# A change to a kernel

A Trainium2 kernel in Tile. Each change is traced through the code before it is run; then its result is given, and at the end why.

## The inputs

From the reference program:

~~~python
D_MODEL = 1024
BATCH = 1
SEQ = 512
DEPTH = 1
CHUNK = 64
N_META = 16
QBLK = 128
SB_HEADS = 8
SB_HEAD_DIM = D_MODEL // SB_HEADS
DF_HEADS = 8
DF_HEAD_DIM = D_MODEL // (2 * DF_HEADS)
SB_W = SB_HEADS * SB_HEAD_DIM
DF_QK_W = DF_HEADS * 2 * DF_HEAD_DIM
DF_V_W = DF_HEADS * 2 * DF_HEAD_DIM
IN_W = 3 * SB_W + 2 * DF_QK_W + DF_V_W
D_FF = -(-(8 * D_MODEL) // (3 * 256)) * 256
EPS = 1e-6
kernel_name = 'hybrid_stickbreak_diffattn_block'
_drawn_inputs = setup_inputs
def setup_inputs(seed: int = 0) -> dict:
    key = jax.random.key(seed)
    ks = jax.random.split(key, 20)
    f32 = jnp.float32
    nrm = lambda k, shape, scale: (jax.random.normal(k, shape, f32) * scale)
    gain = lambda k, shape: 1.0 + 0.05 * jax.random.normal(k, shape, f32)
    return {
        'x': jax.random.normal(ks[0], (BATCH, SEQ, D_MODEL), f32),
        'meta': nrm(ks[1], (N_META, D_MODEL), 1.0),
        'norm_mix_g': gain(ks[2], (DEPTH, D_MODEL)),
        'w_in': nrm(ks[3], (DEPTH, D_MODEL, IN_W), D_MODEL ** -0.5),
        'w_gate': nrm(ks[4], (DEPTH, D_MODEL, 2 * D_MODEL), D_MODEL ** -0.5),
        'b_gate': nrm(ks[5], (DEPTH, 2 * D_MODEL), 0.1),
        'lam_q1': nrm(ks[6], (DEPTH, DF_HEAD_DIM), 0.1),
        'lam_k1': nrm(ks[7], (DEPTH, DF_HEAD_DIM), 0.1),
        'lam_q2': nrm(ks[8], (DEPTH, DF_HEAD_DIM), 0.1),
        'lam_k2': nrm(ks[9], (DEPTH, DF_HEAD_DIM), 0.1),
        'subln_g': gain(ks[10], (DEPTH, 2 * DF_HEAD_DIM)),
        'w_br_sb': nrm(ks[11], (DEPTH, SB_W, D_MODEL), SB_W ** -0.5),
        'w_br_df': nrm(ks[12], (DEPTH, DF_V_W, D_MODEL), DF_V_W ** -0.5),
        'w_out': nrm(ks[13], (DEPTH, D_MODEL, D_MODEL), D_MODEL ** -0.5),
        'norm_ffn_g': gain(ks[14], (DEPTH, D_MODEL)),
        'w_ffn_gate': nrm(ks[15], (DEPTH, D_MODEL, D_FF), D_MODEL ** -0.5),
        'w_ffn_up': nrm(ks[16], (DEPTH, D_MODEL, D_FF), D_MODEL ** -0.5),
        'w_ffn_down': nrm(ks[17], (DEPTH, D_FF, D_MODEL), D_FF ** -0.5),
        'norm_final_g': gain(ks[18], (D_MODEL,)),
    }
def setup_inputs(seed=0):
    import zlib
    import numpy as np
    out = dict(_drawn_inputs(seed))
    spreads = {}
    factors = {'lam_q1': 172.336, 'lam_k2': 200.0, 'lam_k1': 8.0}
    for name, (base, spread) in spreads.items():
        noise = np.random.default_rng([zlib.crc32(name.encode()), seed]).standard_normal(out[name].shape)
        drawn = base * np.exp(spread * noise) if base else spread * noise
        out[name] = __import__('jax').numpy.asarray(drawn.astype(out[name].dtype))
    for name, factor in factors.items():
        out[name] = (out[name] * factor).astype(out[name].dtype)
    return out
~~~

## The kernel

This version passes the check below. Parts that the changes do not touch are left out, as marked.

~~~python
import math
from contextlib import ExitStack
import concourse.bass as bass
import concourse.tile as tile
from concourse import mybir
from concourse.masks import make_identity
from concourse._compat import with_exitstack
F32 = mybir.dt.float32
F32R = mybir.dt.float32r
BF16 = mybir.dt.bfloat16
AF = mybir.ActivationFunctionType
ALU = mybir.AluOpType
AX = mybir.AxisListType
P = 128
D = 1024
SEQ = 512
NM = 16
L = NM + SEQ
KT = D // P
# ... lines 20 to 22 left out
NQ = SEQ // P
DFF = 2816
NFF = DFF // P
# ... lines 26 to 36 left out
def block_kernel(ctx: ExitStack, tc: tile.TileContext, x, meta, norm_mix_g, w_in, w_gate, b_gate,
# ... lines 38 to 44 left out
    wpool = ctx.enter_context(tc.tile_pool(name="wpool", bufs=4))
    xtp = ctx.enter_context(tc.tile_pool(name="xtp", bufs=1))
    small = ctx.enter_context(tc.tile_pool(name="small", bufs=4))
    ps_z = ctx.enter_context(tc.tile_pool(name="ps_z", bufs=2, space=PSUM))
    ps_mm = ctx.enter_context(tc.tile_pool(name="ps_mm", bufs=4, space=PSUM))
    def mm_tile():
        return ps_mm.tile([P, 512], F32, tag="mm", name="mm")
    def tr_tile():
        return ps_mm.tile([P, 512], F32, tag="mm", name="tr")
# ... lines 54 to 60 left out
    def split(hi, lo, src, lo_eng=None, hi_copy=None, after=None):
        cast["last"] = (hi_copy or nc.scalar.copy)(hi, src)
# ... lines 63 to 69 left out
    def cols(key, view, c0):
        stream.append((key, view, c0, P, 0, KT))
    def rows(key, view, c0, k0):
        stream.append((key, view, c0, 512, k0, k0 + 2))
# ... lines 74 to 98 left out
    OUT = (("a11", "b11", 0), ("s1", "t1", 2), ("s2", "t2", 0), ("s4", "b22", 2), ("s3", "t3", 0), ("a12", "b21", 1),
           ("a22", "t4", 0))
    out_at = {"a11": (0, 0), "a12": (4, 0), "a21": (0, 512), "a22": (4, 512)}
    for w, _, _ in OUT:
        for k0 in (0, 2):
# ... lines 104 to 108 left out
    for f in range(NFF):
        cols(("fg", f), w_fg, f * P)
        cols(("fu", f), w_fu, f * P)
    NK = NFF // 2
    DK = range(0, NK, 2)
    w_sum = {(n, k0): sums_dram.tile([P, 2, 512], F32, name=f"d{n}_{k0}") for n in ("s1", "s2", "s3", "s4") for k0 in DK}
    raw_at = {"a11": (0, 0), "a12": (NK, 0), "a21": (0, 512), "a22": (NK, 512)}
    DOWN = (("a11", "b11", 0), ("a12", "b21", 1), ("s1", "t1", 2), ("s2", "t2", 0), ("s4", "b22", 2), ("s3", "t3", 0),
            ("a22", "t4", 0))
    for w, _, _ in DOWN:
        for k0 in DK:
            if w in raw_at:
                k, c0 = raw_at[w]
                stream.append((("down", w, k0), w_fd, c0, 512, k + k0, k + min(k0 + 2, NK)))
            else:
                stream.append((("down", w, k0), w_sum[w, k0], 0, 512, 0, min(2, NK - k0)))
# ... lines 125 to 128 left out
    def sum_jobs(raw, kept, ks):
        return [lambda to=to, of=of, k0=k0, i=i: summed_in(kept(to, k0), (raw if of[0] == "a" else kept)(of, k0), i > 3)
                for i, (to, of) in enumerate((("s1", "a21"), ("s2", "a11"), ("s3", "a21"), ("s4", "a12"),
                                              ("s1", "a22"), ("s3", "a11"), ("s2", "s1"), ("s4", "s2")))
# ... lines 133 to 154 left out
    def stage_one():
# ... lines 156 to 158 left out
        key, view, c0, cw, k0, k1 = stream[n]
# ... lines 160 to 172 left out
                st = wpool.tile([P, 1024 // cw, cw], F32, tag="wst", bufs=3, name="wst")[:, 0:k1 - k0]
            else:
                st = fpools["slots"][:, slot, 0:k1 - k0]
        staged.append(st)
# ... lines 177 to 183 left out
        k, _, _, cw, k0, k1 = stream[n]
        loaded[k] = tuple(wpool.tile([P, 1024 // cw, cw], F32R, tag=t, name=t)[:, 0:k1 - k0] for t in ("wh", "wl"))
        return loaded[k]
    def generic(n):
        wh, wl = parts(n)
        split(wh, wl, staged[n], nc.gpsimd if n < 3 else None, after="qy" if n == first_down else None)
# ... lines 190 to 192 left out
        return tuple(wpool.tile([P, KT, P], F32R, tag=t, name=t) for t in ("wh", "wl"))
    def c1(f, g, u, pool, bufs):
        wh, wl = chunk()
# ... lines 196 to 203 left out
        wh, wl = chunk()
# ... lines 205 to 207 left out
    def c3(f, g, u, pool, bufs):
        nc.vector.tensor_tensor(u[:, K1], g[:, K1], u[:, K1], op=ALU.add)
        wh, wl = chunk()
        split(wh, wl, u)
        ops[f, "s3"], ops[f, "a22"] = (wh[:, K1], wl[:, K1]), (wh[:, K2], wl[:, K2])
# ... lines 213 to 215 left out
        wh, wl = chunk()
# ... lines 217 to 219 left out
    for n in range(START, first_ffn):
# ... lines 221 to 224 left out
        for fn in fns:
            prep_at[key if fn is generic else (fn, key[0:2])] = len(prep)
            prep.append((fn, n if fn is generic else key[0:2]))
# ... lines 228 to 239 left out
        at = at_of[key]
# ... lines 241 to 253 left out
        (wh, wl), (ah, al) = w, act
        mm3(ps, [(wh[:, k], wl[:, k], ah[:, k, tok], al[:, k, tok]) for k in range(*ks)], ks[0] == 0, ks[1] == KT)
    def halves(key, act, tok, evac, by_token=False):
        cell = {}
        def piece(hf):
            if hf == 0:
                cell["ps"] = mm_tile()
            cs = slice(hf * 256, (hf + 1) * 256)
            proj(cell["ps"][:, cs], weights(key), act, slice(tok.start + cs.start, tok.start + cs.stop))
# ... lines 263 to 275 left out
    xtp.tile([P, 48], F32, name="pad_x")
    xT_h = xtp.tile([P, KT, XP], F32R, tag="xT_h", name="xT_h")
    xT_l = xtp.tile([P, KT, XP], F32R, tag="xT_l", name="xT_l")
# ... lines 279 to 282 left out
    y_part = {n: [ydram.tile([P, SEQ], F32, name=f"{n}_{f}") for f in range(KT)] for n in ("y_sb", "y_df")}
    mid = ExitStack()
    opool = mid.enter_context(tc.tile_pool(name="opool", bufs=2))
    def gate_tile(br):
        return opool.tile([P, XP], F32, tag=f"sg{br}", name="sg")[:, 0:SEQ]
# ... lines 288 to 312 left out
        nc.vector.tensor_scalar(v, ss, scale, EPS if more is None else more, op0=ALU.mult, op1=ALU.add)
# ... lines 314 to 328 left out
    ALL = slice(0, SEQ)
    att = ExitStack()
    ap_ = att.enter_context(tc.tile_pool(name="att", bufs=1))
# ... lines 332 to 346 left out
    def product(f, w, t, ps, start):
        (wh, wl), (th, tl) = ops[f, w], t
        mm3(ps, [(wh[:, k], wl[:, k], th[:, k], tl[:, k]) for k in range(4)], start, True, True)
    H1, H2 = slice(0, HL), slice(HL, L)
    xsum = {}
    def seven_units(f, vT, k_neg):
# ... lines 353 to 355 left out
        def run(w, t, i, start):
            prepare(prep_at[{"a": c1, "s": c2}[w[0]] if w in ("a11", "a12", "s1", "s2") else c4 if w == "s4" else c3, f] + READY)
            product(f, w, xsum[t], e[i], start)
        def u1():
# ... lines 360 to 363 left out
            with tc.high_priority(offset=EVAC):
                nc.scalar.copy(qq[0][:, 0], e[0])
                nc.vector.tensor_tensor(vT[:, H1], e[1], qq[0][:, 0], op=ALU.add)
        def u2():
            run("s2", "t2", 0, False)
            with tc.high_priority(offset=EVAC):
                nc.scalar.copy(qq[0][:, 1], e[0])
            run("s1", "t1", 2, True)
        def u3():
            run("s3", "t3", 0, False)
            with tc.high_priority(offset=EVAC):
                nc.scalar.copy(qq[1][:, 0], e[0])
                nc.vector.scalar_tensor_tensor(qq[1][:, 1], e[2], -1.0, qq[1][:, 0], op0=ALU.mult, op1=ALU.subtract)
                k_neg(qq[1][:, 1], H2, 1.0)
        def u4():
            run("a22", "t4", 0, False)
# ... lines 380 to 391 left out
    def sum_units():
# ... lines 393 to 395 left out
        for i, n in enumerate(("t1", "t2", "t3", "t4")):
# ... lines 397 to 399 left out
        def steps(ks):
            f = {n: opool.tile([P, 2, HL], F32, tag=f"sg{i % 2}", name="f_" + n) for i, n in enumerate(("t1", "t2", "t3", "t4"))}
# ... lines 402 to 416 left out
            def s2():
                whole("t4", "b21")
                nc.vector.tensor_tensor(f["t4"], f["t2"], f["t4"], op=sub)
                cut("t2", -1.0)
                for n in ("t1", "t3", "t4"):
# ... lines 422 to 424 left out
    def v_units(key, d):
        vT = d["vT"] = ap_.tile([P, L], F32, tag="vT", bufs=1, name="vT")
        def turn():
# ... lines 428 to 434 left out
            nc.scalar.copy(vh, pv[:, 0:3])
            nc.vector.tensor_tensor(vl, pv[:, 0:3], vh.bitcast(F32), op=ALU.subtract)
            nc.scalar.copy(vf[:, 0], pt[:, 3 * P:4 * P])
            nc.scalar.copy(v_s.rearrange("p (t q) -> p t q", q=32)[:, :, 32 - NM:32],
                           vT[:, NM:L].rearrange("p (t q) -> p t q", q=P)[:, :, P - NM:P])
            nc.tensor.transpose(p5[:, 0:P], v_s, ident)
            nc.scalar.copy(vf[:, 1], p5[:, 0:P])
            d["v"] = (vf, vh, vl)
        return kv_units(key, lambda ps, s: nc.scalar.copy(vT[:, s], ps)), turn
    def attn_out(blocks, d, lo_rows):
# ... lines 445 to 449 left out
        def turned():
# ... lines 451 to 456 left out
            for j, pt in enumerate(banks):
                n = 512 - j * P
                c = slice(off[j], off[j] + n)
                nc.scalar.copy(a_h[:, c], pt[:, 0:n])
                nc.vector.tensor_tensor(a_l[:, c], pt[:, 0:n], a_h[:, c].bitcast(F32), op=ALU.subtract)
            nc.scalar.copy(a_f, z1[:, 1, 0:P])
# ... lines 463 to 478 left out
    def sb_units(h):
        d = {}
        qh = ap_.tile([P, SEQ], F32R, tag="qh", name="qh")
        ql = ap_.tile([P, SEQ], F32R, tag="ql", name="ql")
# ... lines 483 to 494 left out
    def sb_head(h, d, o_h, o_l):
# ... lines 496 to 507 left out
        for z, n in ((zA, 416), (zB, HL)):
# ... lines 509 to 521 left out
            res.append(sf)
# ... lines 523 to 528 left out
        nc.scalar.copy(o_h, ps)
        nc.vector.tensor_tensor(o_l, ps, o_h.bitcast(F32), op=ALU.subtract)
    def df_units(h):
        d = {}
        hs = (slice(0, 64), slice(64, 128))
        if h % 2:
            both = opool.tile([P, 4 * L + 2 * SEQ], F32R, tag="y_df", name="dqk", bufs=1)
            q = [both[:, 4 * L + c * SEQ:4 * L + (c + 1) * SEQ] for c in range(2)]
            k = [both[:, 2 * c * L:2 * (c + 1) * L].rearrange("p (a l) -> p a l", a=2) for c in range(2)]
        else:
            q = [ap_.tile([P, SEQ], F32R, tag=("qh", "ql")[c], name=f"dq{c}") for c in range(2)]
# ... lines 540 to 558 left out
    def df_head(h, d, o_h, o_l):
# ... lines 560 to 614 left out
        of = ap_.tile([P, SEQ], F32, tag="of", name="of")
        sq = ap_.tile([P, SEQ], F32, tag="sq", name="sq")
        sqh = ap_.tile([P, SEQ], F32R, tag="a_h", name="sqh")
        sql = ap_.tile([P, SEQ], F32R, tag="a_l", name="sql")
        nc.scalar.copy(of, ps)
        eng = nc.gpsimd if h < NH - 1 else nc.vector
        eng.tensor_tensor(sq, of, of, op=ALU.mult)
        split(sqh, sql, sq, lo_eng=eng)
        def norm():
# ... lines 624 to 629 left out
            nc.vector.tensor_tensor(of, of, sq, op=ALU.mult)
            nc.scalar.activation(o_h, of, AF.Copy, scale=g_sub)
            nc.vector.scalar_tensor_tensor(o_l, of, g_sub, o_h.bitcast(F32), op0=ALU.mult, op1=ALU.subtract)
        late.append(norm)
    def y_units(name, i, o):
        def unit(fs):
            wh, wl = weights((name, i))
            for f in fs:
                ps = mm_tile()
                cs = slice(f % 4 * P, (f % 4 + 1) * P)
                mm3(ps, [(wh[:, k, cs], wl[:, k, cs], o[0][:, k], o[1][:, k]) for k in range(2)])
                if y_out:
                    ys = y_out[0][:, y_count[0] % KT]
                elif y_count[0] % 2:
                    ys = ap_.tile([P, SEQ], F32, tag="ys", bufs=2, name="ys")
# ... lines 645 to 647 left out
                nc.scalar.copy(ys, ps)
# ... lines 649 to 658 left out
    g_part = [ydram.tile([P, SEQ], F32, name=f"g_{br}") for br in range(2)]
# ... lines 660 to 700 left out
    def warm_up(n, to=ps_w, w=512):
        for i in range(n):
            nc.tensor.matmul(to[:, 0:w], lhsT=warm_w[i % 2], rhs=warm[:, 0:w], start=True, stop=True)
# ... lines 704 to 710 left out
    def squares(t, a, on_act):
        if a == 0:
            sums[t] = [small.tile([P, 1], F32, tag=f"ss{i}", name="ss", bufs=2) for i in range(2)]
        half, to = xs[:, t, a * 512:(a + 1) * 512], sums[t][a]
        if on_act:
            nc.scalar.activation(junk[0], half, AF.Square, accum_out=to)
        else:
            nc.vector.tensor_tensor_reduce(junk[1], half, half, scale=1.0, scalar=0.0, op0=ALU.mult, op1=ALU.add,
                                           accum_out=to)
        if a == 0:
            nc.vector.tensor_scalar(to, to, 1.0 / D, EPS, op0=ALU.mult, op1=ALU.add)
# ... lines 722 to 733 left out
    def evac_x(half, k):
        cs = slice(NM + half * 256, NM + (half + 1) * 256)
        p = tb[k % 4][:, k // 4 * 256:(k // 4 + 1) * 256]
        nc.scalar.activation(xT_h[:, k, cs], p, AF.Copy, scale=g_mix[:, k:k + 1])
        nc.vector.scalar_tensor_tensor(xT_l[:, k, cs], p, g_mix[:, k:k + 1], xT_h[:, k, cs].bitcast(F32),
# ... lines 739 to 741 left out
    def split_part(n, a, b, hi=nc.scalar.copy, lo=nc.gpsimd.tensor_tensor):
        wh, wl = loaded[stream[n][0]]
# ... lines 744 to 828 left out
    for br in range(2):
        name, head = (("y_sb", sb_head), ("y_df", df_head))[br]
        if br:
            nc.gpsimd.memset(a_s, 0.0)
            y_out.append(xtp.tile([P, KT, SEQ], F32, tag="y_sb", name="y_out"))
        for h in range(NH):
# ... lines 835 to 839 left out
            if h % 2 == 0:
                o = [opool.tile([P, 2, SEQ], F32R, tag=t, name=t) for t in ("o_h", "o_l")]
# ... lines 842 to 876 left out
    for sg in sg0 + sg1:
        behind(nc.scalar.activation(sg, sg, AF.Sigmoid), "norm")
    att.close()
    mgp = mid.enter_context(tc.tile_pool(name="mgp", bufs=1))
    mg_h = mgp.tile([P, KT, SEQ], F32R, name="mg_h")
    mg_l = mgp.tile([P, KT, SEQ], F32R, name="mg_l")
    def y_back(f):
        got = []
        for name in ("y_sb", "y_df"):
            y = mgp.tile([P, SEQ], F32, tag=name, name=name, bufs=2)
            nc.sync.dma_start(y, y_part[name][f])
            got.append(y)
        return got
    T1, T2 = slice(0, 256), slice(256, 512)
    tp_ctx = ExitStack()
    tp = tp_ctx.enter_context(tc.tile_pool(name="tp", bufs=1, side="right"))
    tsum = {n: tuple(tp.tile([P, 4, 256], F32R, name=f"{n}_{c}") for c in "hl") for n in ("t1", "t2", "t4")}
# ... lines 894 to 897 left out
    def cut(to, k, src, scale=1.0):
        th, tl = (v[:, k] for v in to)
# ... lines 900 to 902 left out
    def merge_sums(f, m):
        k = f % 4
        b11, b12 = mf[:, k, T2], mf[:, k, T1]
        if f < 4:
            split(mg_h[:, f, T2], mg_l[:, f, T2], b11)
            nc.vector.tensor_tensor(b11, b11, b12, op=sub)
            split(*(v[:, k] for v in tsum["t1"]), b11)
        else:
            b21, b22 = m[:, T2], m[:, T1]
            nc.vector.tensor_tensor(b11, b11, b22, op=add)
            cut(tsum["t2"], k, b11, -1.0)
            def rest():
                split(mg_h[:, f], mg_l[:, f], m)
                nc.vector.tensor_tensor(b12, b22, b12, op=sub)
                split(mg_h[:, k, T1], mg_l[:, k, T1], b12)
                nc.vector.tensor_tensor(b21, b11, b21, op=sub)
                split(*(v[:, k] for v in tsum["t4"]), b21)
            if f < KT - 1:
                rest()
            else:
                last_sums.append(rest)
    merge_order = [1, 2, 0, *range(3, KT)]
    ys = [y_back(f) for f in merge_order[:2]]
    for i, f in enumerate(merge_order):
        sg = (sg0, sg1)[i] if i < 2 else [gate_tile(br) for br in range(2)]
        if i + 2 < KT:
            ys.append(y_back(merge_order[i + 2]))
        for br, y in enumerate(ys[i]):
            if f == 0:
                nc.sync.dma_start(sg[br], g_part[br])
                nc.scalar.activation(sg[br], sg[br], AF.Sigmoid)
            elif f > 2:
                for u in gate(br, f, sg[br], AF.Sigmoid):
                    u()
            gated = nc.vector.tensor_tensor(sg[br], sg[br], y, op=ALU.mult)
# ... lines 938 to 941 left out
        m = mf[:, f] if f < 4 else sg[0]
        merged = nc.vector.tensor_tensor(m, sg[0], sg[1], op=ALU.add)
# ... lines 944 to 951 left out
    hT_h, hT_l = (xtp.tile([P, KT, SEQ], F32R, tag=t, name=n)
                  for t, n in (("xT_h", "hT_h"), ("xT_l", "hT_l")))
    hT = (hT_h, hT_l)
    otok = dict(tsum, b11=tuple(v[:, K1, T2] for v in (mg_h, mg_l)), t3=tuple(v[:, K1, T1] for v in (mg_h, mg_l)),
                b21=tuple(v[:, K2, T2] for v in (mg_h, mg_l)), b22=tuple(v[:, K2, T1] for v in (mg_h, mg_l)))
    tsum = dict(tsum)
    tsum["t3"] = tuple(v[:, K1, T2] for v in hT)
    for n, k, t in (("b11", K1, T1), ("b21", K2, T1), ("b22", K2, T2)):
        tsum[n] = tuple(v[:, k, t] for v in hT)
# ... lines 961 to 965 left out
    def turned(tp_):
        cs = slice(tp_ * 256, (tp_ + 1) * 256)
        banks = [z_tile() for _ in range(2)]
        for k in range(0, KT, 2):
# ... lines 970 to 974 left out
            for i in range(2):
                g = g_ffn[:, k + i:k + i + 1]
                p = pt[:, i * 256:(i + 1) * 256]
                nc.scalar.activation(hT_h[:, k + i, cs], p, AF.Copy, scale=g)
                nc.vector.scalar_tensor_tensor(hT_l[:, k + i, cs], p, g, hT_h[:, k + i, cs].bitcast(F32),
# ... lines 980 to 985 left out
                x, y = (bf[0][0], bf[0][1]) if k < 4 else (bf[0][1], bf[1][1])
                cast["bf"] = nc.vector.scalar_tensor_tensor(y[:, k % 4], p, g_ffn[:, k:k + 1], x[:, k % 4], op0=ALU.mult, op1=ALU.subtract)
    def block_sums():
        (b11, b12), (b21, b22) = bf
        sub, add = ALU.subtract, ALU.add
        for n, v in (("t1", b12), ("t2", b22)):
            th, tl = tsum[n]
            nc.scalar.activation(th, v, AF.Copy, scale=-1.0)
            nc.vector.scalar_tensor_tensor(tl, v, -1.0, th.bitcast(F32), op0=ALU.mult, op1=sub)
        nc.vector.tensor_tensor(b11, b22, b11, op=sub)
        nc.vector.tensor_tensor(b21, b22, b21, op=sub)
        for n, v in (("t3", b11), ("t4", b21)):
            split(*tsum[n], v)
    def done(t):
        normed(t)
        if t == 2:
            turned(0)
    e1 = [mm_tile() for _ in range(2)]
    acc = [[mm_tile() for _ in range(2)], e1, [z_tile()[:, 0] for _ in range(2)]]
    def out_steps(i, t):
        w, b, e = OUT[i]
        ah, al = otok[b]
        q = slice(t * P, (t + 1) * P)
        for k in range(4):
            wh, wl = weights(("out", w, k // 2 * 2))
            mm3(acc[e][t], [(ah[:, k, q], al[:, k, q], wh[:, k % 2], wl[:, k % 2])],
                k == 0 and w in ("a11", "s1", "a12"), k == 3, True)
    def to_out(t, half, ps, op, last=False):
        cs = slice(half * 512, (half + 1) * 512)
        with tc.high_priority(offset=EVAC):
            nc.vector.tensor_tensor(hres[:, t, cs], hres[:, t, cs], ps, op=op)
        if last:
            sq = mgp.tile([P, 512], F32, tag="y_sb", bufs=2, name="sq")
            s0, s1 = ssq[t][:, 0:1], ssq[t][:, 1:2]
            nc.scalar.activation(sq, hres[:, t, cs], AF.Square, accum_out=(s1 if half else s0))
            if half == 0:
                nc.vector.tensor_scalar(s0, s0, 1.0 / D, EPS, op0=ALU.mult, op1=ALU.add)
            else:
                done(t)
    for i in range(5):
        for t in range(2):
            out_steps(i, t)
            if (i, t) == (1, 0):
                prepare(prep_at["out", "s2", 2])
                last_sums.pop()()
            ps = acc[OUT[i][2]][t]
            if i == 0:
                to_out(2 + t, 0, ps, add)
            elif i == 1:
                to_out(t, 1, ps, sub)
            elif i == 2:
                to_out(t, 0, ps, add)
            elif i == 3:
                to_out(t, 0, ps, add, True)
            else:
                to_out(t, 1, ps, sub, True)
    for t in range(2):
        out_steps(5, t)
        to_out(2 + t, 0, acc[1][t], add, True)
        out_steps(6, t)
        to_out(2 + t, 1, acc[0][t], sub, True)
    early = [mm_tile() for _ in range(4)]
    plain = [(n, f) for f in range(2) for n in ("fg", "fu")]
    def early_products(blocks, tok):
        for i in blocks:
            proj(early[i][:, tok], weights(plain[i]), hT, tok)
    early_products((0, 1), T1)
    bank = {}
    def rows_of(f):
        return f, staged[at_of["fg", f]], staged[at_of["fu", f]] if len(staged) > at_of["fu", f] else None, fpools.get("w"), 2
    def first(f):
        bank[f] = [mm_tile()[:, 0:256], mm_tile()[:, 0:256]]
        product(f, "a11", tsum["b11"], bank[f][0], True)
        product(f, "a12", tsum["b21"], bank[f][1], True)
    turned(1)
    early_products((2, 3), T1)
    early_products(range(4), T2)
    stage(at_of["fg", 2] + 1)
    block_sums()
    c1(*rows_of(2))
# ... lines 1066 to 1072 stand in the diff
        fw = inner.enter_context(tc.tile_pool(name="ffw", bufs=1))
        fpools["w"] = fw
        jobs = []
        for f in range(2, NFF):
            jobs += [(c2, f), (c3, f)] + [(c1, f + 1)] * (f + 1 < NFF) + [(c4, f)]
        jobs += [(generic, n) for n in range(first_down, len(stream))]
        made = {"n": 0}
        def ready(upto):
            for fn, f in jobs[made["n"]:upto]:
                if fn is not generic:
                    stage(at_of["fu", f] + 1)
                else:
                    stage(f + 3)
                fn(*((f,) if fn is generic else rows_of(f)))
                if fn is c4:
                    stage(at_of["fu", f] + 6)
            made["n"] = max(made["n"], upto)
        def at_job(fn, f):
            return jobs.index((fn, f))
        def quarter(name, bufs=2):
            return fw.tile([P, 256], F32, tag=name, bufs=bufs, name=name)
        def first_out(f):
            e1, e2 = bank[f]
            sg = fw.tile([P, SEQ], F32, tag="sg", bufs=2, name="sg")
            bank[f] = e1, e2, z_tile()[:, 0, 0:256], sg
            with tc.high_priority(offset=EVAC):
                q1 = quarter("q1")
                nc.scalar.copy(q1, e1)
                nc.vector.tensor_tensor(sg[:, T1], e2, q1, op=ALU.add)
            nc.scalar.activation(sg[:, T1], sg[:, T1], AF.Silu)
        def second(f):
            e1, e2, e3, sg = bank[f]
            qx, qy = quarter("qx"), quarter("qy")
            product(f, "s2", tsum["t2"], e1, False)
            with tc.high_priority(offset=EVAC):
                cast["qx"] = nc.scalar.copy(qx, e1)
            ready(at_job(c3, f) + 2)
            product(f, "s1", tsum["t1"], e3, True)
            product(f, "s3", tsum["t3"], e1, False)
            with tc.high_priority(offset=EVAC):
                cast["qy"] = nc.scalar.copy(qy, e1)
                nc.vector.tensor_tensor(qy, e3, qy, op=ALU.add)
            return qx, qy
# ... lines 1116 to 1136 stand in the diff
        first_out(2)
        dw, acts = None, []
        order_of = [(w, b, e, k0) for w, b, e in DOWN for k0 in DK]
        pair = {"b11": (0, T1), "b21": (NK, T1), "b22": (NK, T2), "t1": (0, T1), "t3": (0, T2), "t4": (NK, T1)}
        part = {}
        def block(b, k0):
            n = min(2, NK - k0)
# ... lines 1144 to 1150 stand in the diff
                n = min(2, NK - k0)
                pool, tag, bufs = ((dw, "da", 4), (fw, ("wsu", "s21")[i % 2], 2))[i % 8 < 4]
                a = pool.tile([P, 2, 2, 256], F32R, tag=tag, bufs=bufs, name="da")
                src, sign = block(b, k0), -1.0 if b == "t2" else 1.0
                part_h = nc.scalar.activation(a[:, 0, 0:n], src, AF.Copy, scale=sign)
                if i < 2:
                    behind(part_h, "qx")
                nc.vector.scalar_tensor_tensor(a[:, 1, 0:n], src, sign, a[:, 0, 0:n].bitcast(F32), op0=ALU.mult, op1=ALU.subtract)
                acts.append(a)
        def token_sum(name, k0):
            b11, b12, b21, b22 = block("t1", k0), block("t3", k0), block("b21", k0), block("b22", k0)
            to, x, y, op = {"t1": (b11, b11, b12, ALU.subtract), "t2": (block("t2", k0), b11, b22, ALU.add),
                            "t3": (b12, b22, b12, ALU.subtract), "t4": (b21, block("t2", k0), b21, ALU.subtract)}[name]
            nc.vector.tensor_tensor(to, x, y, op=op)
# ... lines 1165 to 1170 stand in the diff
                first_out(f + 1)
            if f == NFF - 1:
                act_parts(3)
            third(f, *rest)
            if f == NFF - 1:
                use_table(LN_EXP)
            ready(at_job(c4, f) + 2)
            tick(1, 1)
        assert not background
        tp_ctx.close()
        dw = inner.enter_context(tc.tile_pool(name="dw", bufs=1, reuse_waits="tile"))
        def down_weights(key):
            ready(jobs.index((generic, at_of[key])) + READY)
            stage(at_of[key] + READY + 6)
            return loaded[key]
        fpools["down"] = down_weights
        fpools["slots"] = xtp.tile([P, NM + KT * SEQ], F32, tag="xT_l", name="slots")[:, NM:].rearrange(
            "p (a b c) -> p a b c", a=4, b=2)
        part["t2"] = xtp.tile([P, NM + KT * SEQ], F32, tag="xT_h", name="t2f")[:, NM:NM + NK * 256].rearrange(
            "p (k t) -> p k t", t=256)
        ov = out[0].rearrange("(t p) d -> p t d", p=P)
        def finish(t):
            r = rstd(ssq[t][:, 1:2], more=ssq[t][:, 0:1])()
            o = outs[t]
            nc.vector.tensor_scalar(o[:, 0:512], o[:, 0:512], r, None, op0=ALU.mult)
            nc.sync.dma_start(ov[:, t, 0:512], o[:, 0:512])
            nc.scalar.activation(o[:, 512:D], o[:, 512:D], AF.Copy, scale=r)
            nc.sync.dma_start(ov[:, t, 512:D], o[:, 512:D])
        outs = {}
        ssq = [small.tile([P, 2], F32, tag=f"ssq{t}", bufs=2, name="ssq") for t in range(NQ)]
        D1, D2 = slice(0, 512), slice(512, D)
        def to_res(t, cs, ps, op):
            nc.vector.tensor_tensor(hres[:, t, cs], hres[:, t, cs], ps, op=op)
        def summed(t, cs):
            sq = dw.tile([P, 512], F32, tag="y_sb", bufs=2, name="sq")[:, 0:cs.stop - cs.start]
            s0, s1 = ssq[t][:, 0:1], ssq[t][:, 1:2]
            nc.scalar.activation(sq, hres[:, t, cs], AF.Square, accum_out=(s1 if cs.start else s0))
            if cs.start == 0:
                nc.vector.tensor_scalar(s0, s0, 1.0 / D, EPS, op0=ALU.mult, op1=ALU.add)
            elif cs.stop < D:
                nc.vector.scalar_tensor_tensor(s0, s1, 1.0 / D, s0, op0=ALU.mult, op1=ALU.add)
        def gained(t, cs):
            if t not in outs:
                outs[t] = dw.tile([P, D], F32, tag="outs", name="outs", bufs=2)
                nc.gpsimd.tensor_tensor(outs[t][:, D1], hres[:, t, D1], gF[:, D1], op=ALU.mult)
            nc.gpsimd.tensor_tensor(outs[t][:, cs], hres[:, t, cs], gF[:, cs], op=ALU.mult)
        zt = [z_tile() for _ in range(2)]
        acc = [[z[:, 0] for z in zt], [mm_tile(), mm_tile()], [z[:, 1] for z in zt]]
        extra = mm_tile()
        add, sub = ALU.add, ALU.subtract
        todo = [(n, k0) for n in ("t1", "t2", "t3", "t4") for k0 in DK]
        def step(i, j, t, c0=0, c1=512, start=False, stop=False):
            w, b, e, k0 = order_of[i]
            act_parts(i + 3)
            wh, wl = weights(("down", w, k0))
            a, q = acts[i], slice(t * P, (t + 1) * P)
            ps = extra if c0 else acc[e][t]
            mm3(ps[:, c0:c1], [(a[:, 0, j, q], a[:, 1, j, q], wh[:, j, c0:c1], wl[:, j, c0:c1])], start, stop, True)
        fresh = {0: 0, 1: 1, 2: 2}
        for ph, (w, b, e) in enumerate(DOWN):
            i0 = ph * len(DK)
            steps = [(i0 + k // 2, k % 2) for k in range(NK)]
            tail = 6 if ph == 6 else 3
            first_k = (lambda k: k == 0) if fresh[e] == ph else (lambda k: False)
            for k in range(0, NK - tail, 2):
                i = i0 + k // 2
                while todo and len(todo) > 24 - i / 1.55:
                    token_sum(*todo.pop(0))
                for t in range(2):
                    for j in range(min(2, NK - tail - k)):
                        if ph == 6 and t:
                            step(i, j, t, 0, 256)
                            step(i, j, t, 256, 512, start=k + j == 0)
                        else:
                            step(i, j, t, start=first_k(k + j))
            for t in range(2):
                for c0, c1 in ((0, 256), (256, 512)) if ph == 6 and t else ((0, 512),):
                    for k, (i, j) in enumerate(steps[NK - tail:]):
                        if t == 0 and j == 0:
                            while todo and len(todo) > 24 - i / 1.55:
# ... lines 1251 to 1253 left out
                    cs = slice(512 + c0, 512 + c1)
# ... lines 1255 to 1273 left out
                    elif w == "a22":
                        to_res(t, cs, ps[:, c0:c1], sub)
                        summed(t, cs)
                        gained(t, cs)
# ... lines 1278 to 1282 left out
_OUTS = [((1, SEQ, D), 'float32')]
def kernel(**inputs):
# ... lines 1285 to 1291 left out
    for name in _INS:
        a = _np.ascontiguousarray(inputs[name])
        arrays[f"in_{name}_dram"] = a
        args.append(nc.dram_tensor(f"in_{name}_dram", a.shape, _mybir.dt.from_np(a.dtype), kind="ExternalInput").ap())
    for i, (shape, dtype) in enumerate(_OUTS):
        dt = _mybir.dt.from_np(_np.dtype(dtype))
        args.append(nc.dram_tensor(f"out_{i}_dram", shape, dt, kind="ExternalOutput").ap())
# ... lines 1299 to 1303 left out
~~~

## The check

Each version is built for the chip and then run in the instruction-level simulator with its race detector on. The run must end, and the outputs must be finite and agree with the reference within bounds. A version can fail by a data race, a semaphore race, a deadlock, NaN or inf, wrong values, a read of memory that it has not written, or a refusal by the build. The simulator fills memory that was never written with NaN and refuses most reads of bytes that still belong to an earlier tile. Tile gives a tile its slot at its first write; tiles of one tag take their slots in the order in which the code first writes them, while other ready work may be reordered; a deadlock over slots is found when the kernel is built.

## Change 1, to the kernel above

~~~diff
--- before.py
+++ after.py
@@ -1066,7 +1066,15 @@
     use_table("silu_and_others")
     mid.close()
     with tc.tile_pool(name="ffn", bufs=1) as fp:
-        aT = fp.tile([P, NFF, SEQ], F32, name="aT")
+        CUT = 17
+        aT = [fp.tile([P, CUT, SEQ], F32, name="aT")]
+        t4_copy = fp.tile([P, NFF - CUT, SEQ], F32R, tag="aT_end", name="t4_copy").rearrange(
+            "p a (b t) -> p (a b) t", t=256)
+        t4_copy = t4_copy[:, 0:4], t4_copy[:, 4:8]
+        def ff(a, b, cs=ALL):
+            if b > CUT and len(aT) == 1:
+                aT.append(fp.tile([P, NFF - CUT, SEQ], F32, tag="aT_end", name="aT_end"))
+            return aT[0][:, a:b, cs] if b <= CUT else aT[1][:, a - CUT:b - CUT, cs]
         gF = fp.tile([P, D], F32, name="gF")
         nc.gpsimd.dma_start(gF, norm_final_g.rearrange("(o d) -> o d", o=1).broadcast_to([P, D]))
         inner = ExitStack()
@@ -1116,21 +1124,21 @@
         def third(f, qx, qy):
             e1, e2, e3, sg = bank[f]
             def up():
-                product(f, "a22", tsum["t4"], e1, False)
+                product(f, "a22", t4_copy if f in (3, 7, 11, 15) else tsum["t4"], e1, False)
                 with tc.high_priority(offset=EVAC):
-                    nc.vector.scalar_tensor_tensor(aT[:, f, T1], e1, -1.0, sg[:, T1], op0=ALU.mult, op1=ALU.mult)
+                    nc.vector.scalar_tensor_tensor(ff(f, f + 1, T1)[:, 0], e1, -1.0, sg[:, T1], op0=ALU.mult, op1=ALU.mult)
             def gate_and_up():
                 product(f, "s4", tsum["b22"], e3, False)
                 with tc.high_priority(offset=EVAC):
                     nc.vector.tensor_tensor(sg[:, T2], e3, qx, op=ALU.add)
                 nc.scalar.activation(sg[:, T2], sg[:, T2], AF.Silu)
-                nc.vector.scalar_tensor_tensor(aT[:, f, T2], qy, -1.0, sg[:, T2], op0=ALU.mult, op1=ALU.mult)
+                nc.vector.scalar_tensor_tensor(ff(f, f + 1, T2)[:, 0], qy, -1.0, sg[:, T2], op0=ALU.mult, op1=ALU.mult)
             for half in (up, gate_and_up) if f < NFF - 1 else (gate_and_up, up):
                 half()
         for f in range(2):
             sg = fw.tile([P, SEQ], F32, tag="sg", bufs=2, name="sg")
             nc.scalar.activation(sg, early[2 * f], AF.Silu)
-            nc.vector.tensor_tensor(aT[:, f], early[2 * f + 1], sg, op=ALU.mult)
+            nc.vector.tensor_tensor(ff(f, f + 1)[:, 0], early[2 * f + 1], sg, op=ALU.mult)
         with tc.high_priority(offset=EVAC):
             ready(1)
         first(2)
@@ -1144,7 +1152,7 @@
             if b == "t2":
                 return part["t2"][:, k0:k0 + n]
             k, cs = pair[b]
-            return aT[:, k + k0:k + k0 + n, cs]
+            return ff(k + k0, k + k0 + n, cs)
         def act_parts(upto):
             for i in range(len(acts), min(len(order_of), upto)):
                 _, b, _, k0 = order_of[i]
@@ -1165,6 +1173,9 @@
         for f in range(2, NFF):
             ready(at_job(c2, f) + 3)
             rest = second(f)
+            if f == 2:
+                for to, of in zip(t4_copy, tsum["t4"]):
+                    nc.scalar.copy(to, of.bitcast(F32))
             if f < NFF - 1:
                 ready(at_job(c1, f + 1) + 2)
                 first(f + 1)
~~~

### Trace

1. The hunks, in order.
 - Hunk 1: the tile `aT` [P, 22, 512] F32 becomes a list. Its first entry is a tile [P, 17, 512]. Tag `aT_end` (bufs=1 in pool `ffn`) holds first `t4_copy` [P, 5, 512] F32R, viewed as [P, 10, 256] and cut into two parts of four rows, and later `aT_end` [P, 5, 512] F32. `ff(a, b, cs)` picks the tile.
 - Hunk 2: `third` takes `t4_copy` for f in (3, 7, 11, 15), else `tsum["t4"]`. Three writes of `aT` go through `ff`.
 - Hunk 3: `block` returns `ff(k + k0, k + k0 + n, cs)`.
 - Hunk 4: at f == 2, after `second(2)`, two ScalarE copies fill `t4_copy` from `tsum["t4"]`.

2. Space. The old tile took 22*512*4 = 45056 bytes per partition. The new ones take 17*2048 = 34816 and 5*2048 = 10240, together 45056. Both tenants of `aT_end` have the same shape and element size, so the slot does not grow. `gF` is unchanged. Growth is zero.

3. View shape. `"p a (b t) -> p (a b) t"` with t=256 gives b=2. The steps are 512 for a and 256 for b, so (a b) is one dimension of 10 with step 256. Rows 0:4 and 4:8 are disjoint, and rows 8 and 9 stay unused. Is an unused row ever read? `product` reads `th[:, k]` and `tl[:, k]` for k in range(4), so only rows 0 to 7 are read. Both copies write all four rows of their part.

4. Source of the copy. `tsum = dict(tsum)` keeps the key `t4` as a pair of `tp` tiles [P, 4, 256] F32R. `block_sums()` rewrites them with `split(*tsum[n], v)`, where v is `b21`. The call to `block_sums()` stands before `mid.close()`, hence before the loop. Could the copy take the earlier merge value of t4? That value is written in `merge_sums`, and the second write follows it and precedes the copy in program order; Tile's dependency tracking gives the copy a read-after-write edge on the later write. No printed line writes `tsum["t4"]` after that, and `tp_ctx.close()` comes after the whole loop. So the data is the FFN's t4, and it lives long enough.

5. Value of the copy. The source is read as F32 through `of.bitcast(F32)`, and the destination is F32R. The words in both source parts were produced by writes into F32R tiles. Does a second write into F32R alter them? A value already rounded to that form rounds to itself, and ScalarE computes in fp32, so hi and lo both come across unchanged. Even a loss in the lo part would be small against hi. The matmul sees F32R on both sides, as with `tsum["t4"]`. `zip(t4_copy, tsum["t4"])` pairs hi with hi and lo with lo.

6. Legality of the copy. Operands are SBUF to SBUF, 128 partitions, [P, 4, 256] on each side, steps along the free dimension only. ScalarE reads and writes SBUF, and a plain copy is an operation of that engine. The copies are two independent instructions; neither reads what the other writes. Their neighbours on ScalarE are the `qy` copy of `second(2)` and work from `ready`/`first_out(3)`; these use other tiles.

7. First use. Trip f=2: `third(2)` takes `tsum["t4"]`, since 2 is not in the tuple. Trip f=3: `product(3, "a22", t4_copy, e1, False)` reads what f=2 wrote. The writes come earlier in program order, so PE waits for ScalarE through the tracked dependency. Trips 4, 5 and 6 use `tsum`; trips 7, 11 and 15 use the copy, with no write to it between.

8. Slot handover. When does the second tenant appear? `ff(f, f + 1, T1)` has b = f+1. At f=16, b is 17, `b > CUT` is false, and `aT[0][:, 16:17]` is the last row of the first tile. At f=17, b is 18 and `len(aT) == 1`, so `aT_end` is made. The last access to `t4_copy` is the f=15 product, two trips earlier. The first write of `aT_end`, the DVE operation in `up` of trip 17, must wait for those PE reads.

9. Does that wait close a cycle? The f=15 product needs its weights, its bank `e1` and `t4_copy`. None of them depends on an `aT_end` write of trip 17. The write sits under `high_priority`, but its own input `e1` comes from the trip 17 product, later on the same PE queue, where matmuls complete in program order per the Trainium skill's TensorE page. The wait is therefore met. Nothing reads `t4_copy` afterwards, as 19 is not in the tuple.

10. Could an earlier call make `aT_end` too soon? The calls before trip 17 are f=0 and 1 (b = 1, 2) and trips 2 to 16 (b up to 17). `act_parts(3)` runs only at f=21, and takes b11 with k0 = 0, 2, 4, so b is at most 6. No call comes too soon.

11. Straddling. A range with a < 17 < b would give a negative start in `aT[1]`. NK = 11, DK = 0, 2, 4, 6, 8, 10. For k=0 the ranges end at 11 or less. For k=11 they are 11-13, 13-15, 15-17, 17-19, 19-21 and 21-22 (n = min(2, 1) = 1). The cut falls exactly between 15-17 and 17-19. In `aT[1]` the indices become 0:2, 2:4 and 4:5, within 5 rows.

12. Coverage. Trips 17 to 21 write T1 in `up` and T2 in `gate_and_up`; f=21 only swaps their order. Local rows 0 to 4 are complete in both halves before `token_sum` or `act_parts` reads b21, b22 or t4. Row 4 at k0=10 is `aT[1][:, 4:5]`. Every read of a token sum reaches the same tile that its writer used, since `token_sum` and `act_parts` both go through `block`.

13. Operand shapes. `ff(f, f + 1, T1)[:, 0]` is [P, 256], matching `e1` and `sg[:, T1]`. `ff(f, f + 1)[:, 0]` uses `ALL = slice(0, SEQ)` and is [P, 512], matching `early[...]` and `sg`. Each up-projection write still has one PSUM input and one SBUF input.

14. Earlier writing of the region. Rows beyond 17 used to be written late; the `aT_end` bytes are now written in trip 2, and may overlie tiles of `mid`. Do readers of `mid` still run? `mid.close()` follows `block_sums()` and `c1`, so the old accessors precede the copy in program order, and the copy has to wait for their releases. `tp` is on `side="right"` and still open, so it is not overlaid. The wait points backwards only.

15. Remaining names. `CUT`, `ff`, `to` and `of` are bound in the outer function; the printed closures that use `to` or `of` take them as parameters, lambda defaults or locals. A use in an omitted line cannot be traced. No printed line still indexes `aT` as a single tile.

16. Weighing. The riskiest new access is the first write of `aT_end` over `t4_copy`; the tuple ending at 15 against the creation at f=17 closes it. The next is the block cut at 17, closed by NK = 11 and step 2. No fault was found; the forecast is that the outputs match.

Verdict before the run: it passes the check (chance of passing: 92 in 100).

### Result

The version passed the check. It also gave the right result on a Trainium2 chip.

## Why change 1 passed

A near version deadlocked:

~~~text
DeadlockException: Deadlock detected!
Tile slots_9670 (needed by I-9681, InstDMACopy from kernel.py::178) is waiting for a slot of tag 'xT_l' of pool 'xtp' (bufs=1); all of that tag's slots are held by hT_l_6465.
Tile t4_copy_7219 (needed by I-7220, InstTensorCopy from kernel.py::1079) is waiting for a slot of tag 't4_copy' (without tag= or offset=, a tile's tag is its name) of pool 'ffw' (bufs=1); all of that tag's slots are held by t4_copy_7217.
Tile sg_7893 (needed by I-7897, InstTensorTensor from kernel.py::1106) is waiting for a slot of tag 'sg' (without tag= or offset=, a tile's tag is its name) of pool 'ffw' (bufs=2); all of that tag's slots are held by sg_7258, sg_7766.
[cut]
~~~

From that version to this one (the hunks that bear on the fault; 3 others are left out):

~~~diff
--- before.py
+++ after.py
@@ -1067,5 +1067,13 @@
     mid.close()
     with tc.tile_pool(name="ffn", bufs=1) as fp:
-        aT = fp.tile([P, NFF, SEQ], F32, name="aT")
+        CUT = 17
+        aT = [fp.tile([P, CUT, SEQ], F32, name="aT")]
+        t4_copy = fp.tile([P, NFF - CUT, SEQ], F32R, tag="aT_end", name="t4_copy").rearrange(
+            "p a (b t) -> p (a b) t", t=256)
+        t4_copy = t4_copy[:, 0:4], t4_copy[:, 4:8]
+        def ff(a, b, cs=ALL):
+            if b > CUT and len(aT) == 1:
+                aT.append(fp.tile([P, NFF - CUT, SEQ], F32, tag="aT_end", name="aT_end"))
+            return aT[0][:, a:b, cs] if b <= CUT else aT[1][:, a - CUT:b - CUT, cs]
         gF = fp.tile([P, D], F32, name="gF")
         nc.gpsimd.dma_start(gF, norm_final_g.rearrange("(o d) -> o d", o=1).broadcast_to([P, D]))
@@ -1073,9 +1081,4 @@
         fw = inner.enter_context(tc.tile_pool(name="ffw", bufs=1))
         fpools["w"] = fw
-        t4_copy = []
-        def copy_t4():
-            for v in tsum["t4"]:
-                t4_copy.append(fw.tile([P, 4, 256], F32R, name="t4_copy"))
-                nc.scalar.copy(t4_copy[-1], v.bitcast(F32))
         jobs = []
         for f in range(2, NFF):
@@ -1122,7 +1125,7 @@
             e1, e2, e3, sg = bank[f]
             def up():
-                product(f, "a22", t4_copy if f % 4 == 3 else tsum["t4"], e1, False)
+                product(f, "a22", t4_copy if f in (3, 7, 11, 15) else tsum["t4"], e1, False)
                 with tc.high_priority(offset=EVAC):
-                    nc.vector.scalar_tensor_tensor(aT[:, f, T1], e1, -1.0, sg[:, T1], op0=ALU.mult, op1=ALU.mult)
+                    nc.vector.scalar_tensor_tensor(ff(f, f + 1, T1)[:, 0], e1, -1.0, sg[:, T1], op0=ALU.mult, op1=ALU.mult)
             def gate_and_up():
                 product(f, "s4", tsum["b22"], e3, False)
@@ -1172,5 +1175,6 @@
             rest = second(f)
             if f == 2:
-                copy_t4()
+                for to, of in zip(t4_copy, tsum["t4"]):
+                    nc.scalar.copy(to, of.bitcast(F32))
             if f < NFF - 1:
                 ready(at_job(c1, f + 1) + 2)
~~~

The place most easily broken is the pair of t4 copies, hi and lo, which must be live together. `product` reads both in one `mm3` call, at f = 3, 7, 11 and 15. Here they are two disjoint slices, `t4_copy[:, 0:4], t4_copy[:, 4:8]`, of one tile with one slot, so the second copy needs no second slot.

The near version allocated inside the loop of `copy_t4`: `fw.tile([P, 4, 256], F32R, name="t4_copy")` twice, with one tag and bufs=1. The message names this pair: t4_copy_7219, needed by I-7220, waits for the slot held by t4_copy_7217. That first tile is freed only after its last product, which also needs the second. The waits on `sg` and `xT_l` are likely downstream. The rule comes from the message, with the code showing the two tiles.

The second risk is the slot of `aT_end`, also one. It passes to the `aT_end` tile at f = 17, when `b > CUT` first holds. The last reader of `t4_copy` is the f = 15 product, because the tuple `(3, 7, 11, 15)` leaves out 19, which `f % 4 == 3` would include. That combination is not run.

The trace in hindsight. The forecast was right. Steps 3 and 8 decided it: one tile cut in two, and a handover after the last reader. The trace did not weigh two live tiles under one tag with one slot, the near version's fault.

Step 13 is false: "Each up-projection write still has one PSUM input and one SBUF input". The T2 write in `third` takes `qy`, from `quarter("qy")`, and `sg`, both SBUF. The T1 write and the f = 0, 1 writes do take one PSUM input.

Step 5's claim that a rounded value "rounds to itself" and step 14's overlay of `mid` were guesses; step 15 left omitted lines open. The simulator pass settles step 15's names for this build, and the chip's right result shows the copied values good enough.

To carry over. When a change adds a copy of a hi/lo pair, count the tiles alive together under each tag against its bufs. When a later tile reuses that tag, check that the copy's last reader comes before the later tile's first write.
